# A change to a kernel

A Trainium2 kernel in Tile. Each change is traced through the code before it is run; then its result is given, and at the end why.

## The inputs

From the reference program:

~~~python
D_MODEL = 1024
BATCH = 1
SEQ = 1024
DEPTH = 1
DEC_BATCH = 1
DEC_SEQ = 64
PAST_LEN = 128
CHUNK = 64
EPS = 1e-6
ROPE_THETA = 10000.0
N_HEADS_A = 8
N_KV_A = 2
GROUP_A = N_HEADS_A // N_KV_A
HD_A = 64
D_ATT_A = N_HEADS_A * HD_A
D_KV_A = N_KV_A * HD_A
N_IDX_HEADS = 8
D_IDX = 32
D_QIDX = N_IDX_HEADS * D_IDX
IDX_SCALE = (N_IDX_HEADS * D_IDX) ** -0.5
TOPK_MAX = 256
Q_BLOCK = 128
POOL_WINDOWS = (2, 4, 8, 16)
N_POOL_GROUPS = 4
POOL_GROUP = 128
D_POOL = N_POOL_GROUPS * POOL_GROUP
POOL_HIST = 15
N_MEM = 256
N_HEADS_M = 4
HD_M = 128
D_MEM_ATT = N_HEADS_M * HD_M
N_BRANCH = 3
D_FF = -(-(8 * D_MODEL) // (3 * 256)) * 256
IN_WIDTHS = (D_ATT_A, D_KV_A, D_KV_A, D_QIDX, D_IDX, N_IDX_HEADS, D_POOL, D_MEM_ATT, N_BRANCH * D_MODEL)
D_IN = D_ATT_A + 2 * D_KV_A + D_QIDX + D_IDX + N_IDX_HEADS + D_POOL + D_MEM_ATT + N_BRANCH * D_MODEL
kernel_name = 'hybrid_dsa_pool_memory_streaming_step'
_drawn_inputs = setup_inputs
def setup_inputs(seed: int = 0) -> dict:
    key = jax.random.key(seed)
    ks = jax.random.split(key, 32)
    f32 = jnp.float32
    L = DEPTH
    def nrm(k, shape, scale):
        return jax.random.normal(k, shape, f32) * scale
    def gain(k, shape):
        return 1.0 + 0.1 * jax.random.normal(k, shape, f32)
    return {
        'x_prompt': nrm(ks[0], (BATCH, SEQ, D_MODEL), 1.0),
        'x_sample': nrm(ks[1], (DEC_BATCH, DEC_SEQ, D_MODEL), 1.0),
        'mem_prompt': nrm(ks[2], (BATCH, N_MEM, D_MODEL), 1.0),
        'cache_a_k': nrm(ks[3], (L, DEC_BATCH, PAST_LEN, N_KV_A, HD_A), 1.0),
        'cache_a_v': nrm(ks[4], (L, DEC_BATCH, PAST_LEN, N_KV_A, HD_A), 1.0),
        'cache_idx_k': nrm(ks[5], (L, DEC_BATCH, PAST_LEN, D_IDX), 1.0),
        'cache_pool': nrm(ks[6], (L, DEC_BATCH, POOL_HIST, D_POOL), 1.0),
        'cache_mem_k': nrm(ks[7], (L, DEC_BATCH, N_MEM, N_HEADS_M, HD_M), 1.0),
        'cache_mem_v': nrm(ks[8], (L, DEC_BATCH, N_MEM, N_HEADS_M, HD_M), 1.0),
        'g_mix': gain(ks[9], (L, D_MODEL)),
        'w_in': nrm(ks[10], (L, D_MODEL, D_IN), D_MODEL ** -0.5),
        'g_qa': gain(ks[11], (L, HD_A)),
        'g_ka': gain(ks[12], (L, HD_A)),
        'g_kidx': gain(ks[13], (L, D_IDX)),
        'g_qm': gain(ks[14], (L, HD_M)),
        'g_mem': gain(ks[15], (L, D_MODEL)),
        'w_mem_kv': nrm(ks[16], (L, D_MODEL, 2 * D_MEM_ATT), D_MODEL ** -0.5),
        'g_km': gain(ks[17], (L, HD_M)),
        'w_pool': nrm(ks[18], (L, N_POOL_GROUPS, POOL_GROUP, POOL_GROUP), POOL_GROUP ** -0.5),
        's_pool': gain(ks[19], (L, D_POOL)),
        'w_oa': nrm(ks[20], (L, D_ATT_A, D_MODEL), D_ATT_A ** -0.5),
        'w_ob': nrm(ks[21], (L, D_POOL, D_MODEL), D_POOL ** -0.5),
        'w_om': nrm(ks[22], (L, D_MEM_ATT, D_MODEL), D_MEM_ATT ** -0.5),
        'w_out': nrm(ks[23], (L, D_MODEL, D_MODEL), D_MODEL ** -0.5),
        'g_ffn': gain(ks[24], (L, D_MODEL)),
        'w_gate': nrm(ks[25], (L, D_MODEL, D_FF), D_MODEL ** -0.5),
        'w_up': nrm(ks[26], (L, D_MODEL, D_FF), D_MODEL ** -0.5),
        'w_down': nrm(ks[27], (L, D_FF, D_MODEL), D_FF ** -0.5),
    }
def setup_inputs(seed=0):
    import zlib
    import numpy as np
    out = dict(_drawn_inputs(seed))
    spreads = {}
    factors = {'g_qa': 4.926, 'g_qm': 8.0}
    for name, (base, spread) in spreads.items():
        noise = np.random.default_rng([zlib.crc32(name.encode()), seed]).standard_normal(out[name].shape)
        drawn = base * np.exp(spread * noise) if base else spread * noise
        out[name] = jnp.asarray(drawn.astype(out[name].dtype))
    for name, factor in factors.items():
        out[name] = (out[name] * factor).astype(out[name].dtype)
    return out
~~~

## The kernel

This version passes the check below. Parts that the changes do not touch are left out, as marked.

~~~python
from contextlib import ExitStack
import concourse.bass as bass
import concourse.tile as tile
from concourse import mybir
from concourse._compat import with_exitstack
from concourse.masks import make_identity
F32 = mybir.dt.float32
F32R = mybir.dt.float32r
AF = mybir.ActivationFunctionType
OP = mybir.AluOpType
AX = mybir.AxisListType
PSUM = bass.MemoryType.PSUM
DRAM = bass.MemoryType.DRAM
D = 1024
KT = D // 128
SEQ = 1024
DEC = 64
PAST = 128
T = SEQ + DEC
NB = 9
TS = [(b * 128, min(128, T - b * 128)) for b in range(NB)]
# ... lines 22 to 26 left out
HA, HDA = 8, 64
# ... lines 28 to 40 left out
def encoder_step(ctx: ExitStack, tc: tile.TileContext, a: dict, o: list):
    nc = tc.nc
    V, A, G, PE, SP = nc.vector, nc.scalar, nc.gpsimd, nc.tensor, nc.sync
# ... lines 44 to 46 left out
    dram = ctx.enter_context(tc.tile_pool(name="dram", bufs=1, space=DRAM))
# ... lines 48 to 60 left out
        SP.dma_start(dst, bass.AP(tensor=src.tensor, offset=src.offset + off, ap=[[0, 128], [1, n]]))
# ... lines 62 to 80 left out
    def split_tiles():
        return [wl.tile([128, 1024], F32R, name=nm, tag=nm, bufs=2) for nm in ("whi", "wlo")]
    def wblock(src, shape, raw=None, hl_=None):
        n = 1
        for s in shape:
            n *= s
        letters = "abc"[:len(shape)]
        pat = f"p ({' '.join(letters)}) -> p {' '.join(letters)}"
        kw = {l: s for l, s in zip(letters, shape)}
        raw = (raw_tile() if raw is None else raw)[:, :n]
        hi, lo = [t[:, :n] for t in (hl_ or split_tiles())]
        SP.dma_start(raw.rearrange(pat, **kw), src)
        round_hi(hi, raw)
        lo_of(lo, raw, hi)
        return hi.rearrange(pat, **kw), lo.rearrange(pat, **kw)
    last_mm = [None]
    def matmul3(ps, pairs):
        n = len(pairs) * 3
        i = 0
        for lh, ll, rh, rl in pairs:
            for l, r in ((lh, rh), (lh, rl), (ll, rh)):
                last_mm[0] = PE.matmul(ps, l, r, start=i == 0, stop=i == n - 1).ins
                i += 1
# ... lines 104 to 106 left out
    def transpose_split(src, n, hi, lo):
        for g in range(0, KT, 4):
# ... lines 109 to 119 left out
        rstd(r[:n], ss[:n], 1.0 / D)
        V.scalar_tensor_tensor(h[:n], xt[:n], r[:n], g[:n], op0=OP.mult, op1=OP.mult)
        return h
    def rope(pool, out, src, n, heads, hd, C, S):
        half = hd // 2
        sz = heads * hd
        t1 = pool.tile([128, 288], F32, name="rope1", tag="rope1", bufs=1)[:n, :sz].rearrange("p (h d) -> p h d", h=heads)
        t2 = pool.tile([128, 288], F32, name="rope2", tag="rope2", bufs=1)[:n, :sz].rearrange("p (h d) -> p h d", h=heads)
        V.tensor_tensor(t1, src, C[:n, None, :].to_broadcast([n, heads, hd]), op=OP.mult)
        V.tensor_tensor(t2[:, :, :half], src[:, :, half:], S[:n, None, :half].to_broadcast([n, heads, half]), op=OP.mult)
        V.tensor_tensor(t2[:, :, half:], src[:, :, :half], S[:n, None, half:].to_broadcast([n, heads, half]), op=OP.mult)
        V.tensor_tensor(out, t1, t2, op=OP.add)
    def token_major(w, b, n_out):
        t0, n = TS[b]
        ps = mm()[:n, :n_out]
        matmul3(ps, [(hh[:, k, t0:t0 + n], hl[:, k, t0:t0 + n], w[0][:, k], w[1][:, k]) for k in range(KT)])
        return ps
    def tm_weights(pool, src, n, bufs=1):
        hi = pool.tile([128, KT, n], F32R, name="tmhi", tag="tmhi", bufs=bufs)
        lo = pool.tile([128, KT, n], F32R, name="tmlo", tag="tmlo", bufs=bufs)
        step = 1024 // n
        for k0 in range(0, KT, step):
            k1 = min(KT, k0 + step)
            raw = wp.tile([128, 1024], F32, name="raw", tag="raw", bufs=3)[:, :(k1 - k0) * n]
            raw = raw.rearrange("p (k j) -> p k j", j=n)
            SP.dma_start(raw, src[:, k0:k1])
            round_hi(hi[:, k0:k1], raw)
            lo_of(lo[:, k0:k1], raw, hi[:, k0:k1])
        return hi, lo
    def chunks_of(n):
        return [(0, n)] if n <= 512 else [(0, n // 2), (n // 2, n // 2)]
    def bank_view(ps, n):
        c = chunks_of(n)
        return ps.rearrange("p (c x) -> p c x", x=512)[:, :len(c), :c[0][1]]
    def as_view(t, n):
        return t.rearrange("p (c x) -> p c x", x=chunks_of(n)[0][1])
    side_m = dram.tile([KT, 2, 128, T], F32, name="side_m")
    side_a = dram.tile([KT, 2, 128, T], F32, name="side_a")
    gate_b = dram.tile([KT, 128, T], F32, name="gate_b")
    q_t = dram.tile([NB, 128, HA, 128], F32, name="q_t")
    q_m = dram.tile([T, 512], F32, name="q_m")
    k_t = dram.tile([128, 2, 2, SEQ + PAST + DEC], F32, name="k_t")
# ... lines 162 to 167 stand in the diff
        return wp.tile([128, 1024], F32, name="raw", tag="raw", bufs=3)
    def head_norm(pool, ps, n, heads, hd, out):
        junk = pool.tile([128, 128], F32, name="hjunk", tag="hjunk", bufs=1)
        ss = pool.tile([128, heads], F32, name="hss", tag="hss", bufs=2)
        for h in range(heads):
            A.activation(junk[:n, :hd], ps[:, h * hd:(h + 1) * hd], AF.Square, accum_out=ss[:n, h:h + 1])
        r = pool.tile([128, heads], F32, name="hr", tag="hr", bufs=2)
        rstd(r[:n], ss[:n], 1.0 / hd)
        pv = ps.rearrange("p (h d) -> p h d", h=heads)
        V.tensor_tensor(out, pv, r[:n, :, None].to_broadcast([n, heads, hd]), op=OP.mult)
    def gate_block(w, xh_, xl_, ps):
        matmul3(ps, [(w[0][:, k], w[1][:, k], xh_[:, k], xl_[:, k]) for k in range(KT)])
    sel_c = tc.tile_pool(name="sel", bufs=1, side="right")
    sel = sel_c.__enter__()
    nkey = [128 * (b + 1) for b in range(8)] + [PAST + DEC]
    score = [sel.tile([128, nkey[b]], F32, name=f"score{b}") for b in range(NB)]
    hpool_c = tc.tile_pool(name="hpool", bufs=1, side="right")
    fil = hpool = hpool_c.__enter__()
    hh = hpool.tile([128, KT, T], F32R, name="hh")
    hl = hpool.tile([128, KT, T], F32R, name="hl")
    def fraw():
        return fil.tile([128, 1024], F32, name="fraw", tag="fraw", bufs=1)
    def fgate(f):
        return wblock(a["w_gates"][f], (KT, 128), fraw())
    def fps(cn):
        return psum[0].tile([128, 512], F32, name="fl", tag="fl", bufs=n_fl[0])[:, :cn]
    def fsig(w, c0, cn):
        ps = fps(cn)
        gate_block(w, hh[:, :, c0:c0 + cn], hl[:, :, c0:c0 + cn], ps)
        sg = fil.tile([128, 384], F32, name="fsg", tag="fsg", bufs=FSG)[:, :cn]
        A.activation(sg, ps, AF.Tanh, scale=0.5)
        return sg
    first = []
    ip_c = tc.tile_pool(name="idx", bufs=1)
    ip = ip_c.__enter__()
    with tc.tile_pool(name="xphase", bufs=1) as xp:
        gmix = xp.tile([128, D], F32, name="gmix")
        for b in range(NB):
            t0, n = TS[b]
            xt = xp.tile([128, D], F32, name="xt", tag="xt", bufs=2) if b % 2 else raw_tile()
            SP.dma_start(xt[:n], xrows(b))
            if b == 0:
# ... lines 210 to 216 left out
            transpose_split(xt, n, hh[:, :, t0:t0 + n], hl[:, :, t0:t0 + n])
# ... lines 218 to 223 left out
    if True:
# ... lines 225 to 231 left out
        kstack = ip.tile([128, SEQ + PAST + DEC], F32R, name="kstack")
# ... lines 233 to 242 left out
        stack_key(ck, 128, SEQ)
# ... lines 244 to 260 left out
        def idx_trans(b, qr, wv):
            t0, n = TS[b]
            stack_key(qr[:n, 8], n, t0 if b < 8 else SEQ + PAST)
# ... lines 264 to 277 left out
        def idx_scores(b, qt, wv):
            n = TS[b][1]
            nk = nkey[b]
            k0 = 0 if b < 8 else SEQ
# ... lines 282 to 301 left out
    with tc.tile_pool(name="mem", bufs=1) as mp:
# ... lines 303 to 306 left out
        mh = mp.tile([128, KT, 256], F32R, name="mh")
        ml = mp.tile([128, KT, 256], F32R, name="ml")
        for i in range(2):
            xt = raw_tile()
# ... lines 311 to 313 left out
        for c in range(4):
            w = tm_weights(mp, a["w_mem_kv"][c], 256)
            for i in range(2):
                ts = slice(i * 128, (i + 1) * 128)
                ps = mm()[:, :256]
                matmul3(ps, [(mh[:, k, ts], ml[:, k, ts], w[0][:, k], w[1][:, k]) for k in range(KT)])
# ... lines 320 to 322 left out
                if c < 2:
                    head_norm(mp, ps, 128, 2, 128, kv)
                    V.tensor_tensor(kv, kv, gkm[:, None, :].to_broadcast([128, 2, 128]), op=OP.mult)
                    SP.dma_start(o[6][ts, cs], kf)
                    SP.dma_start(mem_k[ts, cs], kf)
                else:
                    A.copy(kf, ps)
                    SP.dma_start(o[7][ts, cs], kf)
                    SP.dma_start(mem_v[ts, cs], kf)
    bp_c = tc.tile_pool(name="bmix", bufs=1)
    bp = bp_c.__enter__()
    bh = bp.tile([128, 4, T], F32R, name="bh")
    bl = bp.tile([128, 4, T], F32R, name="bl")
    if True:
        W0 = 15 + SEQ + 15
# ... lines 338 to 342 left out
        with tc.tile_pool(name="pool", bufs=1) as pp:
            fix = pp.tile([128, 4, 16], F32, name="fix")
            SP.dma_start(fix, bass.AP(tensor=a["fix"].tensor, offset=a["fix"].offset, ap=[[0, 128], [16, 4], [1, 16]]))
            hist = raw_tile()
# ... lines 347 to 352 left out
            pwr = raw_tile()[:, :512]
# ... lines 354 to 356 left out
            def pooled(g, ph, pl):
                for c0, cn in CH:
                    c1 = c0 + cn
                    ps = mm()[:, :cn]
                    matmul3(ps, [(pwh[:, g], pwl[:, g], ph[:, c0:c1], pl[:, c0:c1])])
                    A.activation(bh[:, g, c0:c1], ps, AF.Copy, scale=spool_c[:, g:g + 1])
                    V.scalar_tensor_tensor(bl[:, g, c0:c1], ps, spool_c[:, g:g + 1], bh[:, g, c0:c1].bitcast(F32),
                                           op0=OP.mult, op1=OP.subtract)
            wait = []
            for g, win in enumerate(WINDOWS):
                wts = [pp.tile([128, 1024], F32R, name=nm, tag=nm, bufs=1) for nm in ("uhi", "ulo")]
                wh, wlo = wblock(a["w_ub"][g], (KT, 128), None, wts)
                e = pp.tile([128, E_], F32, name="e", tag="e", bufs=1)
                V.memset(e[:, 0:15], 0.0)
                G.tensor_scalar(e[:, 15 + SEQ:W0], hc[:, g], 1.0, 1.0, op0=OP.mult, op1=OP.mult)
                for c0, cn in CH:
                    ps = mm()
                    gate_block((wh, wlo), hh[:, :, c0:c0 + cn], hl[:, :, c0:c0 + cn], ps[:, :cn])
                    m = min(cn, SEQ - c0)
# ... lines 376 to 381 left out
                PE.transpose(ps[:15, 0:128], e[:, SEQ:SEQ + 15], ident)
# ... lines 383 to 395 left out
                ph = phl.tile([128, T], F32R, name="ph", tag="ph", bufs=1)
                pl = phl.tile([128, T], F32R, name="pl", tag="pl", bufs=1)
                for d0, d1, s0 in ((0, SEQ, 15), (SEQ, T, W0)):
# ... lines 399 to 402 left out
    with tc.tile_pool(name="qm", bufs=1) as tp:
# ... lines 404 to 414 left out
    with tc.tile_pool(name="qa", bufs=1) as qp:
# ... lines 416 to 469 left out
        vc = raw_tile()[:, :128]
        SP.dma_start(vc, a["cache_a_v"])
        keep_v(vc.rearrange("p (k d) -> p k d", k=2), 128, SEQ)
        kc = raw_tile()[:, :128]
        SP.dma_start(kc, a["cache_a_k"])
        last = (key_split(kc.rearrange("p (k d) -> p k d", k=2), 128), 128, keys_to(SEQ, 128))
        tables("g_ka")
        w = tm_weights(qp, a["w_kv"], 256)
        for b in range(NB):
            t0, n = TS[b]
            ps = token_major(w, b, 256)
            kn = qp.tile([128, 4, HDA], F32, name="qn", tag="qn", bufs=2)[:, :2]
            head_norm(qp, ps[:, :128], n, 2, HDA, kn[:n])
            kr = qp.tile([128, 4, HDA], F32, name="qr", tag="qr", bufs=2)
            rope(qp, kr[:n, :2], kn[:n], n, 2, HDA, cosa[:, b], sina[:, b])
            A.copy(kr[:n, 2:].rearrange("p h d -> p (h d)"), ps[:, 128:])
            kf = kr[:n, :2].rearrange("p h d -> p (h d)")
            vf = kr[:n, 2:].rearrange("p h d -> p (h d)")
            SP.dma_start(o[2][t0:t0 + n] if b < 8 else o[8], kf)
            SP.dma_start(o[3][t0:t0 + n] if b < 8 else o[9], vf)
            kd = key_split(kr[:n, :2], n)
            four_t(*last)
            c0 = t0 if b < 8 else SEQ + PAST
            keep_v(kr[:n, 2:], n, c0)
            last = (kd, n, keys_to(c0, n))
        four_t(*last)
    def fill_gate(base, dst, f0=0, f1=KT):
        for f in range(f0, f1):
            w = fgate(base + f)
            for c0, cn in CH:
                A.dma_start(dst[f, :, c0:c0 + cn], fsig(w, c0, cn))
    def fill_ob():
        for f in range(KT):
            if f % 2 == 0:
                ow = wblock(a["w_ob"][f:f + 2].rearrange("f p k j -> p f k j"), (2, 4, 128), fraw())
            for c0, cn in CH:
                c1 = c0 + cn
                pt = fil.tile([128, 384], F32, name="fpt", tag="fpt", bufs=3)[:, :cn]
                SP.dma_start(pt, gate_b[f, :, c0:c1])
                ps = fps(cn)
                matmul3(ps, [(ow[0][:, f % 2, k], ow[1][:, f % 2, k], bh[:, k, c0:c1], bl[:, k, c0:c1]) for k in range(4)])
                V.scalar_tensor_tensor(pt, pt, 1.0, ps, op0=OP.add, op1=OP.mult)
                SP.dma_start(side_m[f, 1, :, c0:c1], pt)
    om_w = {}
    def merge_bufs(src, f, c0, c1):
        t = gp.tile([128, 2, 384], F32, name="gt", tag="gt", bufs=4)[:, :, :c1 - c0]
# ... lines 516 to 529 stand in the diff
    for c0, cn in CH:
        for f, w in enumerate(first):
            A.dma_start(gate_b[f, :, c0:c0 + cn], fsig(w, c0, cn))
    fill_gate(8, gate_b, 2, 8)
    fill_gate(16, side_m[:, 0], 0, 8)
    fill_ob()
    MS = 128 ** -0.5
    if True:
        moh, mol = bh, bl
        gp_c = tc.tile_pool(name="gp", bufs=1)
        gp = gp_c.__enter__()
        with tc.tile_pool(name="matw", bufs=1) as mp:
            def mem_softmax(ps, n):
                pv = ps[:n].rearrange("p (h m) -> p h m", h=2)
                mx = mp.tile([128, 2], F32, name="mx", tag="mx", bufs=3)[:n]
                V.tensor_reduce(mx, pv, axis=AX.X, op=OP.max)
                V.tensor_scalar(mx, mx, -MS, None, op0=OP.mult)
                ex = mp.tile([128, 2, 256], F32, name="ex", tag="ex", bufs=2)[:n]
                sm = mp.tile([128, 2], F32, name="sm", tag="sm", bufs=3)[:n]
                for h in range(2):
                    A.activation(ex[:, h], pv[:, h], AF.Exp, bias=mx[:, h:h + 1], scale=MS, accum_out=sm[:, h:h + 1])
                V.reciprocal(sm, sm)
                for h in range(2):
                    G.tensor_scalar(ex[:, h], ex[:, h], sm[:, h:h + 1], 0.5, op0=OP.mult, op1=OP.mult)
                return ex
            def probs_t(ex, n):
                pt = mm()
                for j in range(4):
                    PE.transpose(pt[:, j * 128:j * 128 + n], ex[:, j // 2, (j % 2) * 128:(j % 2) * 128 + 128], ident[:n, :n])
                return pt.rearrange("p (j t) -> p j t", j=4)[:, :, :n]
            def mem_tiles(ksrc, vsrc, half):
                cs = slice(half * 256, half * 256 + 256)
                kc = raw_tile()[:, :512].rearrange("p (i c) -> p i c", i=2)
                SP.dma_start(kc, ksrc[:, cs].rearrange("(i p) c -> p i c", p=128))
                vc = raw_tile()[:, :512].rearrange("p (i c) -> p i c", i=2)
                SP.dma_start(vc, vsrc[:, cs].rearrange("(i p) c -> p i c", p=128))
                pt = mm()
                for h in range(2):
                    for i in range(2):
                        PE.transpose(pt[:, h * 256 + i * 128:h * 256 + i * 128 + 128], kc[:, i, h * 128:(h + 1) * 128], ident)
                return pt, vc
            def queries(t0, n, half):
                qn = mp.tile([128, 256], F32, name="qn", tag="qn", bufs=2)[:n]
                SP.dma_start(qn, q_m[t0:t0 + n, half * 256:half * 256 + 256])
                ps = mm()
# ... lines 575 to 580 stand in the diff
            def gates_between(lag=2):
                while gates and (not lag or (KT * 3 - len(gates)) * 11 // 12 <= len(steps) - 1):
                    f, (c0, cn) = gates.pop(0)
                    if c0 == 0:
                        gate_w[:] = fgate(f)
                    with tc.issue_after(steps[max(0, len(steps) - 1 - lag)]):
                        A.dma_start(side_a[f, 0, :, c0:c0 + cn], fsig(gate_w, c0, cn))
            for half in range(2):
                hs2 = slice(2 * half, 2 * half + 2)
                pt, vc = mem_tiles(mem_k, mem_v, half)
                kh = mp.tile([128, 512], F32R, name="kh", tag="kh", bufs=1)
                kl = mp.tile([128, 512], F32R, name="kl", tag="kl", bufs=1)
                A.copy(kh, pt)
                lo_of(kl, pt, kh)
                vh = mp.tile([128, 2, 256], F32R, name="vh", tag="vh", bufs=1)
                vl = mp.tile([128, 2, 256], F32R, name="vl", tag="vl", bufs=1)
                A.copy(vh, vc)
                lo_of(vl, vc, vh)
                def query_of(t):
                    ps = queries(t * 128, 128, half)
                    qh = mp.tile([128, 256], F32R, name="qh", tag="qh", bufs=2)
                    ql = mp.tile([128, 256], F32R, name="ql", tag="ql", bufs=2)
                    A.activation(qh, ps, AF.Copy, scale=gqm_c)
                    V.scalar_tensor_tensor(ql, ps, gqm_c, qh.bitcast(F32), op0=OP.mult, op1=OP.subtract)
                    return qh, ql
                def probs_of(qh, ql):
                    lg = mm()
                    for h in range(2):
                        hs = slice(h * 128, (h + 1) * 128)
                        ms = slice(h * 256, (h + 1) * 256)
                        matmul3(lg[:, ms], [(qh[:, hs], ql[:, hs], kh[:, ms], kl[:, ms])])
                    return mem_softmax(lg, 128)
                def values_of(t, ex, pp_):
                    i = t % 2
                    if i == 0:
                        pp_[:] = [mp.tile([128, 4, 256], F32R, name="ph", tag="ph", bufs=1),
                                  mp.tile([128, 4, 256], F32R, name="pl", tag="pl", bufs=1)]
                    ph, pl = pp_
                    js = slice(i * 128, (i + 1) * 128)
                    pt = probs_t(ex, 128)
                    A.copy(ph[:, :, js], pt)
                    lo_of(pl[:, :, js], pt, ph[:, :, js])
                    if i == 0:
                        return
                    ps = mm()
                    for h in range(2):
                        hs = slice(h * 128, (h + 1) * 128)
                        matmul3(ps[:, h * 256:(h + 1) * 256],
                                [(vh[:, i, hs], vl[:, i, hs], ph[:, h * 2 + i], pl[:, h * 2 + i]) for i in range(2)])
                    pv = ps.rearrange("p (h t) -> p h t", h=2)
# ... lines 631 to 636 stand in the diff
                        kct = raw_tile()[:, :512]
                        A.copy(kct, pt)
                        sm_[:] = [vc, kct]
                    if t == 2:
                        ps = queries(SEQ, 64, half)
                        qs = mp.tile([128, 128], F32, name="qss", tag="qss", bufs=1)
                        A.activation(qs, ps, AF.Copy, scale=gqm_c)
                        sm_.append(qs)
                    if t == 4:
                        lg = mm()
                        for h in range(2):
                            PE.matmul(lg[:64, h * 256:(h + 1) * 256], sm_[2][:, h * 64:(h + 1) * 64],
                                      sm_[1][:, h * 256:(h + 1) * 256], start=True, stop=True)
                        sm_.append(mem_softmax(lg, 64))
                    if t == 6:
                        pt = probs_t(sm_[3], 64)
                        pT = mp.tile([128, 256], F32, name="pTs", tag="qn", bufs=2).rearrange("p (j t) -> p j t", j=4)
                        A.copy(pT, pt)
                        sm_.append(pT)
                    if t == 7:
                        ps = mm()[:, :128]
                        for h in range(2):
                            for i in range(2):
                                PE.matmul(ps[:, h * 64:(h + 1) * 64], sm_[0][:, i, h * 128:(h + 1) * 128],
                                          sm_[4][:, h * 2 + i], start=i == 0, stop=i == 1)
# ... lines 662 to 667 stand in the diff
                        qs_[t] = query_of(t)
                    if 0 <= t - 1 < 8:
                        exs[t - 1] = probs_of(*qs_[t - 1])
                    if 0 <= t - 3 < 8:
                        values_of(t - 3, exs[t - 3], pp_)
# ... lines 673 to 679 stand in the diff
    kv_c = tc.tile_pool(name="kvp", bufs=1)
    kT = kv_c.__enter__().tile([128, 2, 2, SEQ + PAST + DEC], F32R, name="kT")
    def load_keys(c0, c1):
        SP.dma_start(kT[:, :, :, c0:c1].bitcast(F32), k_t[:, :, :, c0:c1])
    load_keys(0, 384)
    for b in range(2):
        V.memset(score[b], 0.0)
        V.memset(score[b][0:64, nkey[b] - 64:], -NEG)
    def select(tag, tiles, on_act):
        ns = len(tiles)
        def small(name, dt=F32):
            return hpool.tile([128, ns], dt, name=f"{name}_{tag}")
        junk = hpool.tile([128, max(nkey[b] for b in tiles)], F16, name=f"junk_{tag}")
        ssum, cut0, cuta, cutb, sgn = small("ssum"), small("cut0"), small("cuta"), small("cutb"), small("sgn")
        tbit, cand, hit = small("tbit", I32), small("cand", I32), small("hit", I32)
        V.memset(ssum, 0.0)
        V.memset(tbit, -2 ** 31 if on_act else 0)
        cols = [(j, b, TS[b][1], nkey[b], 256 if b < 8 else 48) for j, b in enumerate(tiles)]
        for j, b, n, nk, k in cols:
            js = slice(j, j + 1)
            if on_act:
                va, vb_ = float(2 * k - nk - 1), 0.0
            else:
                va, vb_ = k - (nk + 1) / 2.0, (nk + 1) / 2.0
            V.memset(cuta[:, js], va)
            V.memset(cutb[:, js], vb_)
            V.memset(cut0[:, js], va + vb_)
            if b < 8:
                V.memset(score[b][0:64, nk - 64:], INADM)
        def count(bias, scale=None):
            for j, b, n, nk, k in cols:
                sc = score[b][:n]
                bj = 0.0 if bias is None else bias[:n, j:j + 1]
                sj = ssum[:n, j:j + 1]
                if on_act:
                    A.activation(junk[:n, :nk], sc, AF.Sign, bias=bj,
                                 scale=1.0 if scale is None else scale[:n, j:j + 1], accum_out=sj)
                else:
                    V.tensor_scalar(junk[:n, :nk], sc, bj, None, op0=OP.is_ge, op1=OP.add, accum_out=sj)
        def signed(b, n, j):
            V.tensor_scalar(score[b][:n], score[b][:n], sgn[:n, j:j + 1], None, op0=OP.mult)
        count(None)
# ... lines 722 to 743 left out
            for j, b, n, nk, k in cols:
                V.tensor_scalar(snk[:, j:j + 1], cuta[:, j:j + 1], 0.5, (1 + nk) / 2.0, op0=OP.mult, op1=OP.add)
                signed(b, n, j)
                V.tensor_scalar(junk[:n, :nk], score[b][:n], cand[:n, j:j + 1].bitcast(F32), None,
                                op0=OP.is_ge, op1=OP.add, accum_out=ssum[:n, j:j + 1])
            V.tensor_tensor(hit, ssum, snk, op=OP.is_ge)
            V.copy_predicated(tbit, hit, cand)
        thr, rank, step, got = small("thr"), small("rank"), small("step"), small("got")
        V.tensor_tensor(thr, tbit.bitcast(F32), sgn, op=OP.mult)
        V.memset(rank, 0.0)
        for j, b, n, nk, k in cols:
            signed(b, n, j)
            V.memset(cut0[:, j:j + 1], float(2 * k - nk) if on_act else float(k))
            s = score[b][:n]
            above = junk[:n, :nk]
            V.tensor_scalar(above, s, thr[:n, j:j + 1], 4096.0, op0=OP.is_gt, op1=OP.mult)
            V.scalar_tensor_tensor(s, s, thr[:n, j:j + 1], ramp[:n, :nk], op0=OP.is_equal, op1=OP.mult)
            V.tensor_tensor(s, s, above, op=OP.add)
        for bit in range(10, -1, -1):
            if on_act:
                V.tensor_scalar(step, rank, -1.0, 0.5 - 2.0 ** bit, op0=OP.mult, op1=OP.add)
            else:
                V.tensor_scalar(step, rank, 2.0 ** bit, None, op0=OP.add)
            count(step)
            V.tensor_tensor(got, ssum, cut0, op=OP.is_ge)
            V.scalar_tensor_tensor(rank, got, 2.0 ** bit, rank, op0=OP.mult, op1=OP.add)
        for j, b, n, nk, k in cols:
            V.tensor_scalar(score[b][:n], score[b][:n], rank[:n, j:j + 1], -NEG, op0=OP.is_lt, op1=OP.mult)
    ramp = hpool.tile([128, 1024], F16, name="ramp")
    G.iota(ramp, pattern=[[-1, 1024]], base=1024, channel_multiplier=0, allow_small_or_imprecise_dtypes=True)
    select("a", ACT_SEL, True)
    select("v", DVE_SEL, False)
    hpool_c.__exit__(None, None, None)
    ps1_c.__exit__(None, None, None)
    ps2_c = tc.tile_pool(name="ps2", bufs=1, space=PSUM)
    psum[0] = ps2_c.__enter__()
    n_mm[0], n_fl[0] = 2, 1
    kv2_c = tc.tile_pool(name="kvp2", bufs=1, side="right")
    kvp = kv2_c.__enter__()
    vb = kvp.tile([128, 10, 2, 2, HDA], F32R, name="vb")
    aoh, aol = bh, bl
    ORDER = (0, 2, 1, 3)
    BLOCKS = (2, 0, 1, 3, 8, 4, 5, 6, 7)
# ... lines 787 to 799 stand in the diff
                    load_values(0, 4)
                if b == 3:
                    load_values(4, 9)
                    SP.dma_start(vb[:64, 9].rearrange("p k s d -> p (k s d)").bitcast(F32),
# ... lines 804 to 809 stand in the diff
            if True:
                probs = []
                sm = ap_.tile([128, 4], F32, name="sm", tag="sm", bufs=4)[:n]
                for g in ORDER:
                    h = kv * 4 + g
                    if nk > 512:
                        lg = tr()
                    elif g in (0, 1):
                        lp = tr()
                        lg = lp[:, :512]
                    else:
                        lg = lp[:, 512:]
                    for i, (c, cn) in enumerate(chunks_of(nk)):
                        for s in range(2):
                            PE.matmul(lg[:n, i * 512:i * 512 + cn], qT[:, h, :n], kT[:, kv, s, k0 + c:k0 + c + cn],
                                      start=s == 0, stop=s == 1)
                    pr = wide("pr")[:n, :nk]
                    mx = ap_.tile([128, 1], F32, name="mx", tag="mx", bufs=4)[:n]
                    V.tensor_tensor_reduce(as_view(pr, nk), bank_view(lg, nk)[:n], as_view(score[b][:n], nk),
                                           scale=1.0, scalar=3.4e38, op0=OP.add, op1=OP.min, accum_out=mx)
                    A.activation(pr, pr, AF.Exp, bias=mx, scale=-1.0, accum_out=sm[:, len(probs):len(probs) + 1])
                    probs.append(pr)
                G.tensor_tensor(sm, sm, mone[:n].to_broadcast([n, 4]), op=OP.pow)
                for j, pr in enumerate(probs):
                    G.tensor_scalar(pr, pr, sm[:, j:j + 1], 0.5, op0=OP.mult, op1=OP.mult)
                return probs
        def values(b, kv, probs):
            t0, n = TS[b]
            nk = nkey[b]
            blocks = [(j * 128, 128, j) for j in range(nk // 128)] if b < 8 else [(0, 128, 8), (128, 64, 9)]
            if True:
                acc = psum[0].tile([128, 512], F32, name="acc", tag="acc", bufs=1)[:, :4 * n]
                nj = len(blocks)
                for ji, (c, cn, vi) in enumerate(blocks):
                    pt = mm() if rest or ji % 3 != 2 else fps(512)
                    for i in range(4):
                        PE.transpose(pt[:cn, i * n:(i + 1) * n], probs[i][:, c:c + cn], ident[:n, :n])
                    ph = ap_.tile([128, 512], F32R, name="ph", tag="ph", bufs=3)[:cn, :4 * n]
                    pl = ap_.tile([128, 512], F32R, name="pl", tag="pl", bufs=3)[:cn, :4 * n]
                    A.copy(ph, pt[:cn, :4 * n])
                    lo_of(pl, pt[:cn, :4 * n], ph)
                    vv = vb[:cn, vi, kv].rearrange("p s d -> p (s d)")
                    for i, r in enumerate((ph, pl)):
                        PE.matmul(acc, vv, r, start=ji == 0 and i == 0, stop=ji == nj - 1 and i == 1)
                ot = ap_.tile([128, 2, 256], F32, name="ot", tag="ot", bufs=1)[:, :, :2 * n]
                A.copy(ot[0:64, 0], acc[64:128, :2 * n])
                A.copy(ot[64:128, 0], acc[0:64, 2 * n:])
                V.tensor_tensor(ot[0:64, 1], acc[0:64, :2 * n], ot[0:64, 0], op=OP.add)
                V.tensor_tensor(ot[64:128, 1], acc[64:128, 2 * n:], ot[64:128, 0], op=OP.add)
                av = ot[:, 1].rearrange("p (c t) -> p c t", c=2)
                cs = slice(kv * 2, kv * 2 + 2)
                A.copy(aoh[:, cs, t0:t0 + n], av)
                lo_of(aol[:, cs, t0:t0 + n], av, aoh[:, cs, t0:t0 + n])
        todo = None
        for i in range(3):
            fill_om(*rest.pop(0), other=i % 3 > 0)
        def fill(upto, n=0):
            while rest and (n > 0 or rest[0][1] <= upto):
                fill_om(*rest.pop(0))
                n -= 1
        for b in BLOCKS:
            qT = queries_t(b)
# ... lines 872 to 878 stand in the diff
        values(*todo)
    kv2_c.__exit__(None, None, None)
    kv_c.__exit__(None, None, None)
    sel_c.__exit__(None, None, None)
    ps2_c.__exit__(None, None, None)
    third[0] = 1
    yp_c = tc.tile_pool(name="yp", bufs=1, side="right")
    yp = yp_c.__enter__()
    ys = [None, yp.tile([128, KT, SETS[1][1]], F32, name="y1")]
    y_d = dram.tile([KT, 128, T], F32, name="y_d")
    mix_c, mixed = [], []
    for i in (1, 0):
        if i == 0:
            y0_c = tc.tile_pool(name="y0p", bufs=1, side="right")
            y0p = y0_c.__enter__()
            ys[0] = y0p.tile([128, KT, SETS[0][1]], F32, name="y0")
        mix_c.append(tc.tile_pool(name=f"mix{i}", bufs=1, side="right"))
        mix = mix_c[-1].__enter__()
        mixed.insert(0, [mix.tile([128, KT, SETS[i][1]], F32R, name=f"x{nm}{i}") for nm in "hl"])
    ps3_c = tc.tile_pool(name="ps3", bufs=1, space=PSUM)
    psum[0] = ctx.enter_context(ps3_c)
    n_mm[0] = 8
    for k in range(KT):
        for i, (t0, n) in enumerate(SETS):
            SP.dma_start(ys[i][:, k], a["x_t"][k][:, t0:t0 + n])
    gp_c.__exit__(None, None, None)
    row_c = tc.tile_pool(name="row", bufs=1)
    row = row_c.__enter__()
    for f in range(KT):
        sides = row.tile([128, 2, T], F32, name="side", tag="side", bufs=3)
        SP.dma_start(sides, side_a[f].rearrange("s p t -> p s t"))
        if f % 2 == 0:
            ow = wblock(a["w_oa"][f:f + 2].rearrange("f p k j -> p f k j"), (2, 4, 128))
        for c0, cn in ACH:
            c1 = c0 + cn
            gt, pin = sides[:, 0, c0:c1], sides[:, 1, c0:c1]
            ps = mm()[:, :cn]
            matmul3(ps, [(ow[0][:, f % 2, k], ow[1][:, f % 2, k], aoh[:, k, c0:c1], aol[:, k, c0:c1]) for k in range(4)])
            V.scalar_tensor_tensor(gt, gt, 1.0, ps, op0=OP.add, op1=OP.mult)
            V.tensor_tensor(pin, pin, gt, op=OP.add)
            i = int(c0 >= SETS[1][0])
            d = slice(c0 - SETS[i][0], c1 - SETS[i][0])
            A.copy(mixed[i][0][:, f, d], pin)
# ... lines 922 to 929 left out
    def out_proj(i, between={}):
# ... lines 931 to 933 left out
        for f in range(KT):
            if f in between:
                between[f]()
            wo = wblock(a["w_out"][f], (KT, 128))
            for c0, cn in ([(t0, n)] if n <= 512 else halves(i)):
                c1, d0, d1 = c0 + cn, c0 - t0, c0 - t0 + cn
# ... lines 940 to 942 left out
                SP.dma_start(y_d[f, :, c0:c1], y[:, f, d0:d1])
# ... lines 944 to 950 left out
    def norm_stat(i, sq):
# ... lines 952 to 954 left out
        for j, s in enumerate(starts):
# ... lines 956 to 960 left out
        for j, dg in enumerate(dgs):
            V.tensor_scalar(dg, ident, r[:, j:j + 1], None, op0=OP.mult)
        return dgs, starts
    def norm_rows(i, dgs, starts):
        n = SETS[i][1]
        rb = yp.tile([128, 576], F32, name="rb", tag="rb", bufs=1)
        for c0 in range(0, n, 512):
# ... lines 968 to 973 left out
            c1 = min(c0 + 512, n)
            A.copy(rb[:, c0:c1], ps[:, :c1 - c0])
        return rb
    def combos(pool, i):
        h = SETS[i][1] // 2
        return [[pool.tile([128, 4, h], F32R, name=f"{nm}{q}") for q in range(7)] for nm in ("hi", "lo")]
# ... lines 980 to 998 left out
    def pair_product(name, p, sets, outs, finish, loaded=None):
        raws = []
        for e in range(2):
            raw = raw_tile() if name == "w_up" else fa.tile([128, 1024], F32, name="fr", tag="fr", bufs=2)
            ld = SP.dma_start(raw.rearrange("p (k j) -> p k j", k=KT), a[name][p + e * NP])
# ... lines 1004 to 1049 left out
    def keep_u(i, p, u, t):
        c0, c1 = UC[i], UC[i + 1]
# ... lines 1052 to 1054 left out
        def store():
            SP.dma_start(u_d[p][0, :, c0:c1], b11)
            SP.dma_start(u_d[p][1:3, :, c0:c1].rearrange("q p t -> p q t"), u[:, 1])
            SP.dma_start(u_d[p][3:7, :, c0:c1].rearrange("q p t -> p q t"), t)
        return store
    def down_load(p):
        pool, tag, n = ((dn, "ud", T), (b12_p, "b12", 1024))[p % 2 == 0]
        rs = [pool.tile([128, n], F32, name="dr", tag=tag, bufs=2)[:, :1024] for e in range(2)]
        for e, r in enumerate(rs):
            SP.dma_start(r.rearrange("p (f j) -> p f j", f=KT), a["w_down"][2 * p + e])
# ... lines 1065 to 1071 left out
    def down_store(p, rs):
        for e, r in enumerate(rs):
            SP.dma_start(s_d[p][e], r)
    def direct(p, between={}):
# ... lines 1076 to 1079 left out
        for name in ("w_gate", "w_up"):
            for e in range(2):
                if (name, e) in between:
                    between[name, e]()
                w = wblock(a[name][p + e * NP], (KT, 128))
                for c in range(2):
                    ps = mm()[:, :h]
                    matmul3(ps, [(w[0][:, k], w[1][:, k], blocks[c][k // 4][0][:, k % 4], blocks[c][k // 4][1][:, k % 4])
                                 for k in range(KT)])
# ... lines 1089 to 1094 left out
        keep_u(0, p, gv, raw_tile().rearrange("p (q t) -> p q t", q=4))()
    def hidden(p, sets):
        def out(i, nm, bufs):
            h = SETS[i][1] // 2
            return fu.tile([128, 2, 2, h], F32, name=f"{nm}{i}", tag=f"{nm}{i}", bufs=bufs)
# ... lines 1100 to 1141 left out
    UC = (0, SETS[0][1] // 2, T // 2)
    u_d = [dram.tile([7, 128, T // 2], F32, name=f"u{p}") for p in range(NP)]
    s_d = [dram.tile([2, 128, 1024], F32, name=f"s{p}") for p in range(NP)]
# ... lines 1145 to 1152 left out
    b12_hl = [b12_p.tile([128, 4, 256], F32R, name=f"b12{nm}", tag="b12", bufs=2) for nm in "hl"]
# ... lines 1154 to 1187 left out
    def down_block(q, p):
        early = late is None
        if early:
            raw, uf = raw_tile()[:, :512], fa.tile([128, 1024], F32, name="fr", tag="fr", bufs=2)[:, :T // 2]
            wh, wlo = [t[:, :512] for t in split_tiles()]
            ud = dn.tile([128, T], F32R, name="ud", tag="ud", bufs=2)
            uh, ul = ud[:, :T // 2], ud[:, T // 2:]
        else:
            raw = late.tile([128, 512], F32, name="raw2", tag="raw2", bufs=8)
            uf = late.tile([128, T // 2], F32, name="uf", tag="uf", bufs=8)
            wh, wlo = [late.tile([128, 512], F32R, name=nm, tag=nm, bufs=8) for nm in ("wh2", "wl2")]
            uh, ul = [late.tile([128, T // 2], F32R, name=nm, tag=nm, bufs=8) for nm in ("uh2", "ul2")]
# ... lines 1200 to 1211 left out
    def down_mm(acc, ops, f, i, start, stop):
        wh, wlo, uh, ul = ops
        fs, cs = slice(f * 128, f * 128 + 128), slice(UC[i], UC[i + 1])
        for j, (l, r) in enumerate(((wh, uh), (wh, ul), (wlo, uh))):
# ... lines 1216 to 1219 left out
    for q, first_, last_, fh, c, done in ((4, True, False, 1, 1, False), (2, False, True, 0, 1, False), (1, True, True, 0, 0, False),
# ... lines 1221 to 1232 left out
        for p in range(NP):
# ... lines 1234 to 1239 left out
            if q == 4 and p == 2:
                yl = late.tile([128, KT, T], F32, name="yl")
# ... lines 1242 to 1255 left out
        for f, i in FI:
            for j, ops in enumerate(held):
# ... lines 1258 to 1261 left out
_OUTS = [(1, 1024, 1024), (1, 64, 1024), (1, 1, 1024, 2, 64), (1, 1, 1024, 2, 64), (1, 1, 1024, 32), (1, 1, 15, 512),
         (1, 1, 256, 4, 128), (1, 1, 256, 4, 128), (1, 1, 64, 2, 64), (1, 1, 64, 2, 64), (1, 1, 64, 32), (1, 1, 15, 512)]
_FLAT = [(KT, 128, T), None, (1024, 128), (1024, 128), (1024, 32), (15, 512),
         (256, 512), (256, 512), (64, 128), (64, 128), (64, 32), (15, 512)]
def _rope_tables(np, half):
    inv = np.float32(10000.0) ** (-np.arange(half, dtype=np.float32) / np.float32(half))
    pos = np.concatenate([np.arange(SEQ), PAST + np.arange(DEC), np.zeros(NB * 128 - T, np.int64)]).astype(np.float32)
# ... lines 1269 to 1271 left out
def kernel(**inputs):
# ... lines 1273 to 1281 left out
    for g, win in enumerate(WINDOWS):
# ... lines 1283 to 1286 left out
    arr = {
# ... lines 1288 to 1291 left out
        "x_t": np.concatenate([x["x_prompt"][0], x["x_sample"][0]]).T.reshape(KT, 128, T),
# ... lines 1293 to 1296 left out
        "w_oa": cols(x["w_oa"][0], 128), "w_ob": cols(x["w_ob"][0], 128), "w_om": cols(x["w_om"][0], 128),
        "w_out": cols(x["w_out"][0], 128), "w_gate": cols(x["w_gate"][0], 128), "w_up": cols(x["w_up"][0], 128),
        "w_down": x["w_down"][0].reshape(2, NP, 128, KT, 128).transpose(1, 0, 2, 3, 4).reshape(NF, 128, KT, 128),
# ... lines 1300 to 1309 left out
    outs = [nc.dram_tensor(f"out_{i}_dram", s, F32, kind="ExternalOutput").ap() if s else None for i, s in enumerate(_FLAT)]
# ... lines 1311 to 1313 left out
    y_all = np.asarray(r.results[0]["out_0_dram"]).reshape(D, T).T
    rest = tuple(np.asarray(r.results[0][f"out_{i}_dram"]).reshape(s) for i, s in enumerate(_OUTS) if i > 1)
    return (y_all[:SEQ].reshape(_OUTS[0]), y_all[SEQ:].reshape(_OUTS[1])) + rest
~~~

## The check

Each version is built for the chip and then run in the instruction-level simulator with its race detector on. The run must end, and the outputs must be finite and agree with the reference within bounds. A version can fail by a data race, a semaphore race, a deadlock, NaN or inf, wrong values, a read of memory that it has not written, or a refusal by the build. The simulator fills memory that was never written with NaN and refuses most reads of bytes that still belong to an earlier tile. Tile gives a tile its slot at its first write; tiles of one tag take their slots in the order in which the code first writes them, while other ready work may be reordered; a deadlock over slots is found when the kernel is built.

## Change 1, to the kernel above

~~~diff
--- before.py
+++ after.py
@@ -162,6 +162,7 @@
     v_t = dram.tile([SEQ + PAST + DEC, 2, 2, HDA], F32, name="v_t")
     mem_k = dram.tile([256, 512], F32, name="mem_k")
     mem_v = dram.tile([256, 512], F32, name="mem_v")
+    mo_d = dram.tile([2, 128, 4, T - 384], F32, name="mo_d")
     def xrows(b):
         return a["x_prompt"][b * 128:(b + 1) * 128] if b < 8 else a["x_sample"]
     def raw_tile():
@@ -516,14 +517,15 @@
         SP.dma_start(t, src[f, :, :, c0:c1].rearrange("s p t -> p s t"))
         return t[:, 0], t[:, 1]
     def fill_om(f, ci, other=False):
-        if f % 2 == 0:
-            om_w[ci] = wblock(a["w_om"][f:f + 2].rearrange("f p k j -> p f k j"), (2, 4, 128))
-        ow = om_w[ci]
+        if f % 2 == 0 and ci < 2:
+            om_w[0] = wblock(a["w_om"][f:f + 2].rearrange("f p k j -> p f k j"), (2, 4, 128))
+        ow = om_w[0]
         c0, cn = OCH[ci]
         c1 = c0 + cn
+        oh, ol = [t[:, :, c0 - 384:c1 - 384] for t in mo2] if ci else (bh[:, :, c0:c1], bl[:, :, c0:c1])
         gt, pin = merge_bufs(side_m, f, c0, c1)
         ps = mm()[:, :cn] if other else fps(cn)
-        matmul3(ps, [(ow[0][:, f % 2, k], ow[1][:, f % 2, k], bh[:, k, c0:c1], bl[:, k, c0:c1]) for k in range(4)])
+        matmul3(ps, [(ow[0][:, f % 2, k], ow[1][:, f % 2, k], oh[:, k], ol[:, k]) for k in range(4)])
         V.scalar_tensor_tensor(gt, gt, 1.0, ps, op0=OP.add, op1=OP.mult)
         G.tensor_tensor(pin, pin, gt, op=OP.add)
         SP.dma_start(side_a[f, 1, :, c0:c1], pin)
@@ -575,6 +577,9 @@
                 for h in range(2):
                     PE.transpose(ps[:, h * n:(h + 1) * n], qn[:, h * 128:(h + 1) * 128], ident[:n, :n])
                 return ps[:, :2 * n]
+            def keep_mo(hs2, c0, c1):
+                for i, t in enumerate((moh, mol)):
+                    SP.dma_start(mo_d[i, :, hs2, c0 - 384:c1 - 384], t[:, hs2, c0:c1].bitcast(F32))
             steps = []
             gates = [(f, c) for f in range(KT) for c in CH]
             gate_w = []
@@ -631,6 +636,8 @@
                     ts = slice((t - 1) * 128, (t + 1) * 128)
                     A.copy(moh[:, hs2, ts], pv)
                     lo_of(mol[:, hs2, ts], pv, moh[:, hs2, ts])
+                    if t > 2:
+                        keep_mo(hs2, max(384, ts.start), ts.stop)
                 def sample(t):
                     if t == 1:
                         pt, vc = mem_tiles(a["cache_mem_k"], a["cache_mem_v"], half)
@@ -662,6 +669,7 @@
                         pv = ps.rearrange("p (h t) -> p h t", h=2)
                         A.copy(moh[:, hs2, SEQ:], pv)
                         lo_of(mol[:, hs2, SEQ:], pv, moh[:, hs2, SEQ:])
+                        keep_mo(hs2, SEQ, T)
                 qs_, exs, pp_, sm_ = {}, {}, [], []
                 for t in range(11):
                     if t < 8:
@@ -673,7 +681,8 @@
                     sample(t)
                     steps.append(last_mm[0])
                     gates_between()
-    rest = [(f, ci) for ci in range(3) for f in range(KT)]
+    rest = [(f, 0) for f in range(KT)] + [(f, ci) for f in range(KT) for ci in (1, 2)]
+    mo2 = []
     gates_between(0)
     for _ in range(1):
         fill_om(*rest.pop(0))
@@ -787,13 +796,16 @@
     KEYS_AT = {0: (384, 768), 3: (768, SEQ + PAST + DEC)}
     with tc.tile_pool(name="att", bufs=1, side="right") as ap_:
         def wide(name):
-            return ap_.tile([128, 1024], F32, name=name, tag="pr", bufs=12)
+            wides[0] += 1
+            return raw_tile() if wides[0] % 5 == 0 else ap_.tile([128, 1024], F32, name=name, tag="pr", bufs=8)
+        wides = [0]
+        mo2[:] = [ap_.tile([128, 4, T - 384], F32R, name=f"mo2{nm}") for nm in "hl"]
         def load_values(b0, b1):
             SP.dma_start(vb[:, b0:b1].rearrange("p b k s d -> p b (k s d)").bitcast(F32),
                          v_t[b0 * 128:b1 * 128].rearrange("(b p) k s d -> p b (k s d)", p=128))
         def queries_t(b):
             n = TS[b][1]
-            qT = ap_.tile([128, HA, 128], F32R, name="qT", tag="qT", bufs=3)
+            qT = ap_.tile([128, HA, 128], F32R, name="qT", tag="qT", bufs=2)
             ld = SP.dma_start(qT[:, :, :n].bitcast(F32), q_t[b, :, :, :n])
             with tc.issue_after(ld.ins):
                 if b == BLOCKS[0]:
@@ -804,6 +816,9 @@
                                  v_t[SEQ + PAST:].rearrange("p k s d -> p (k s d)"))
                 if b in KEYS_AT:
                     load_keys(*KEYS_AT[b])
+                if b == BLOCKS[1]:
+                    for i in range(2):
+                        SP.dma_start(mo2[i].bitcast(F32), mo_d[i])
             return qT
         def softmax(b, kv, qT):
             n, nk, k0 = TS[b][1], nkey[b], 0 if b < 8 else SEQ
@@ -872,7 +887,7 @@
             for kv in range(2):
                 probs = softmax(b, kv, qT)
                 if todo:
-                    fill(todo[0] // 3 if todo[0] < 8 else 2)
+                    fill(0)
                     values(*todo)
                 todo = (b, kv, probs)
                 fill(-1, 1)
~~~

### Trace

1. Hunks in order.
- h1: new DRAM tile `mo_d` [2, 128, 4, 704], since T - 384 = 704.
- h2: `fill_om` keeps one weight entry `om_w[0]`. For `ci` of 1 or 2 its moving operands come from `mo2`, shifted by 384; for `ci` 0 from `bh`, `bl`.
- h3: new `keep_mo`, SP DMAs from `moh`/`mol` to `mo_d`.
- h4, h5: `keep_mo` called in `values_of` for `t > 2` and in `sample` at t == 7.
- h6: `rest` becomes eight (f, 0), then (f, 1), (f, 2) paired by f; `mo2 = []`.
- h7: every fifth `wide` takes a `raw` slot; tag `pr` goes from 12 to 8; `mo2` gets two F32R tiles [128, 4, 704]; `qT` goes from 3 to 2.
- h8: `queries_t` loads `mo2` from `mo_d` at `b == BLOCKS[1]`.
- h9: the fill before `values` becomes `fill(0)`.

2. Coverage of `mo_d`. `values_of` returns at even t. At t=1, ts = 0..256 and nothing is kept. At t=3, ts = 256..512, kept from max(384, 256) = 384 to 512. At t=5, 512..768; at t=7, 768..1024. `sample` at t == 7 keeps 1024..1088. The half loop gives hs2 = 0:2 and 2:4. All of 0..704 is written for both i and all four heads. Each `keep_mo` follows the `A.copy` and `lo_of` that write those columns, so Tile has both dependencies. Both sides are SBUF and DRAM with `bitcast(F32)`, so no dtype cast is asked of the SP queue (the Trainium skill's DMA page ties casts to GpSimd). No gap here.

3. Weights. `if f % 2 == 0 and ci < 2:` reloads at (0,0), (2,0), (4,0), (6,0), then at (0,1), (2,1), and so on. (0,2), (1,1), (1,2) reuse the block of (0,1), which holds f 0 and 1, and (2,1) reloads. `ow[0][:, f % 2, k]` picks the right half. Does (f,2) ever meet another pair's block? The pairing in `rest` puts (f,2) straight after (f,1), so no.

4. Does `values` overwrite `bh`/`bl` columns that a later `fill_om` still needs? `values(2, ...)` writes columns 256..384. The definition of `OCH` is left out, but the new offset of 384 and the old `todo[0] // 3` fit chunk 0 = 0..384. `fill(0)` empties all (f, 0) entries first, and the later chunks no longer read `bh`. Closed by `fill(0)` standing before `values(*todo)`.

5. Who writes `mo2` before its first read? The tiles are created in `mo2[:] = [ap_.tile(...)...]`; that gives no bytes. The only writer is `SP.dma_start(mo2[i].bitcast(F32), mo_d[i])` under `if b == BLOCKS[1]:`. With `BLOCKS = (2, 0, 1, 3, 8, 4, 5, 6, 7)` that is b = 0, the second trip of `for b in BLOCKS: qT = queries_t(b)`. The number of `fill_om` calls made in the first trip decides the matter.

6. Popping `rest` by hand.
- After the gates: `for _ in range(1)` pops (0,0).
- In the `att` block: `for i in range(3)` pops (1,0), (2,0), (3,0). Left: (4,0)..(7,0), then (0,1), (0,2), ...
- b=2: `queries_t(2)` loads qT and, as `BLOCKS[0]`, values 0..4. The `mo2` branch is not taken.
- b=2, kv=0: `todo` is None, so there is no forced fill. `fill(-1, 1)` has n=1, pops (4,0), n becomes 0, and 0 <= -1 is false, so it stops.
- b=2, kv=1: `todo` = (2, 0, probs). `fill(0)` pops (5,0), (6,0), (7,0) and stops at (0,1), since 1 <= 0 is false. `values(2, 0, ...)` runs. `todo` is reset. `fill(-1, 1)` has n=1, so `n > 0` holds and it pops (0,1) whatever its chunk.
- b=0: only now does `queries_t(0)` issue the two `mo2` loads.

7. Is (0,1) really a reader of `mo2`? With ci = 1, `oh, ol = [t[:, :, c0 - 384:c1 - 384] for t in mo2] if ci else ...` takes the tiles, which exist by then, so Python raises no unpack error. `matmul3` then issues 12 matmuls with `oh[:, k]` and `ol[:, k]` as moving operands. These stand in the code before any write of either tile.

8. Could Tile move the load ahead of the matmuls? Dependencies are recorded in code order, so the DMA that comes later is a write after a read, and must wait for those matmuls. Nothing records a read after write for (0,1). `tc.issue_after(ld.ins)` only queues the load behind the qT load. Could left-out code pop fewer entries first? No extra pop would bring (0,1) later, and `fill(0)` at b=2, kv=1 clears every ci 0 entry in any case. No printed line between writes `mo2`.

9. How it shows. The tile gets its slot at its first write, and at (0,1) there has been none. Either the read is refused as touching an unwritten tile or bytes of an earlier tile, or the matmul takes whatever lies there, NaN where never written, into `pin` and `side_a`. The first event in each case is a read of unwritten memory. A builder that treats the unallocated tile as a slot wait would name it differently, but the printed lines do not show that.

10. Slots of `pr` and `raw`. Wides 1-4 belong to the first softmax, 5-8 to the second with 5 in `raw`, and 9-12 to the third with 10 in `raw`. `values` of the previous set runs before the next softmax, so at most eight probability tiles are live; at most two of them sit in `raw`, which has three slots, so one stays for `wblock`. It closes on that count.

11. Space in `att`. Removed: 4 × 4096 for `pr` and 4096 for qT, 20480 bytes. Added: 2 × 4 × 704 × 4 = 22528. Net growth is 2048 bytes per partition; the total cannot be formed from what is printed, and growth is small.

12. Two qT slots: b's qT is read only in its own two `softmax` calls, so two slots rotate without a cycle.

13. Weighing. The one certain fault on every schedule is the read of `mo2` by `fill_om(0, 1)` at b=2, kv=1, one block trip before the loads that fill it. Space is a remote second. The forecast is failure by a read of memory not yet written, with NaN or a build stop as the less likely label.

Verdict before the run: it reads memory that it has not written, or goes out of bounds (chance of passing: 4 in 100).

### Result

The version read memory that it had not written, or went out of bounds.

~~~text
RuntimeError: Attempt to read data for sbuf tensor mo2h_8581 (id: 1029) accessed memory that's potentially conflicting with
  - hh_105 (line 187, id: 19)
~~~

## Trying a fix

Steps 5 to 8 found this fault: `mo2h_8581` is the `mo2` tile that (0, 1) reads at b = 2, kv = 1, before its load; its bytes still belong to `hh_105`. The repair must put both loads before that call in code order, and `queries_t(2)` does.

~~~diff
--- before.py
+++ after.py
@@ -817,5 +817,5 @@
                 if b in KEYS_AT:
                     load_keys(*KEYS_AT[b])
-                if b == BLOCKS[1]:
+                if b == BLOCKS[0]:
                     for i in range(2):
                         SP.dma_start(mo2[i].bitcast(F32), mo_d[i])
~~~

`queries_t(2)` now records both `mo2` loads before any call with `ci` of 1 or 2; the calls before it in `att` read `bh` and `bl`. All 704 columns of `mo_d` are stored by then, and the tiles and their sizes are unchanged. At most two probability tiles occupy the three `raw` slots, so a deadlock is unlikely. Chance of passing: 88 in 100.

The patched version passed the check.

The run confirms that, with both loads recorded at b = 2, the check passes; the patched version was not run on a chip. The patch cures the fault and adds no order beyond what the readers need. It gives up the loads' later place, behind the second block's `qT` load. Holding back `fill(-1, 1)` at b = 2, kv = 1 should also mend it, since (0, 1) would then be popped after the loads at b = 0; that was not run. No hunk was tested alone, so none is proven by itself.

## Why change 1 failed

Tile orders accesses as the code records them, so a load that stands later cannot be the source of an earlier read; it must instead follow it. This rule comes from Tile's tracking of reads and writes. Before the change, `fill_om` took `bh` and `bl` for every chunk, and those were written before it in the code.

A chip would be harmed (not run): the matmuls would take leftover bytes as operands, and the result goes through `pin` into `side_a`.

The trace in hindsight. Steps 5 to 8 decided it, and they hold.

Step 10's "`values` of the previous set runs before the next softmax" is false of the softmax that directly follows a set, and holds only of the one after that. The code calls `softmax(b, kv, qT)` first and `values(*todo)` after it. Two sets therefore overlap; the bound of eight live tiles, with at most two in `raw`, still holds.

Step 9 left the form open, and the result settles it as a refused read. Slots, closed in steps 10 and 12, and space, which step 11 left without a total, did no harm in the patched version, which keeps those lines. Step 4 leaned on the unprinted `OCH`.

To carry over. When a change moves a consumer onto a copy that is reloaded later, pop the work queue by hand up to the load and check that no call, whether it pops by chunk like `fill(0)` or by count like `fill(-1, 1)`, takes an entry that needs the copy first.
